# A change to a kernel

A Trainium2 kernel in Tile. Each change is traced through the code before it is run; then its result is given, and at the end why.

## The inputs

From the reference program:

~~~python
D_MODEL = 1024
BATCH = 1
SEQ = 1024
DEPTH = 2
CHUNK = 64
N_A = DEPTH // 2
N_B = DEPTH - N_A
GMLP_BLOCK = 128
GATE_DIM = 2 * D_MODEL
A_GROUPS = 8
A_GROUP_DIM = GATE_DIM // A_GROUPS
B_HEADS = 8
QK_NOPE = 128
QK_ROPE = 64
V_HEAD = 128
Q_LORA = 384
KV_LORA = 256
ROPE_THETA = 10000.0
Q_BLOCK = 128
D_FF = 4 * D_MODEL
EPS = 1e-6
kernel_name = "yoco_gmlp_mla_sqrelu_trunk"
_drawn_inputs = setup_inputs
def setup_inputs(seed: int = 0) -> dict:
    key = jax.random.key(seed)
    ks = jax.random.split(key, 24)
    def nrm(k, shape, fan_in, mult=1.0):
        return jax.random.normal(k, shape, jnp.float32) * (mult * fan_in ** -0.5)
    def gain(k, shape):
        return 1.0 + 0.05 * jax.random.normal(k, shape, jnp.float32)
    x = jax.random.normal(ks[0], (BATCH, SEQ, D_MODEL), jnp.float32)
    offset = jax.random.randint(ks[1], (BATCH, 1), 0, 4096, dtype=jnp.int32)
    positions = offset + jnp.arange(SEQ, dtype=jnp.int32)[None, :]
    return {
        "x": x,
        "positions": positions,
        "norm_mix_g": gain(ks[2], (DEPTH, D_MODEL)),
        "norm_mlp_g": gain(ks[3], (DEPTH, D_MODEL)),
        "a_w_in": nrm(ks[4], (N_A, D_MODEL, 2 * GATE_DIM), D_MODEL),
        "a_ln_v_g": gain(ks[5], (N_A, GATE_DIM)),
        "a_ln_v_b": 0.02 * jax.random.normal(ks[6], (N_A, GATE_DIM), jnp.float32),
        "a_w_s": nrm(ks[7], (N_A, A_GROUPS, GMLP_BLOCK, GMLP_BLOCK), GMLP_BLOCK, 0.5),
        "a_b_s": 1.0 + 0.1 * jax.random.normal(ks[8], (N_A, A_GROUPS, GMLP_BLOCK), jnp.float32),
        "a_w_out": nrm(ks[9], (N_A, GATE_DIM, D_MODEL), GATE_DIM),
        "b_w_q_a": nrm(ks[10], (N_B, D_MODEL, Q_LORA), D_MODEL),
        "b_q_norm_g": gain(ks[11], (N_B, Q_LORA)),
        "b_w_q_b": nrm(ks[12], (N_B, Q_LORA, B_HEADS * (QK_NOPE + QK_ROPE)), Q_LORA),
        "b_w_o": nrm(ks[13], (N_B, B_HEADS * V_HEAD, D_MODEL), B_HEADS * V_HEAD),
        "kv_src_norm_g": gain(ks[14], (D_MODEL,)),
        "kv_w_a": nrm(ks[15], (D_MODEL, KV_LORA + QK_ROPE), D_MODEL),
        "kv_a_norm_g": gain(ks[16], (KV_LORA,)),
        "kv_w_b": nrm(ks[17], (KV_LORA, B_HEADS * (QK_NOPE + V_HEAD)), KV_LORA),
        "mlp_w1": nrm(ks[18], (DEPTH, D_MODEL, D_FF), D_MODEL),
        "mlp_w2": nrm(ks[19], (DEPTH, D_FF, D_MODEL), D_FF, 0.5),
        "final_norm_g": gain(ks[20], (D_MODEL,)),
    }
def setup_inputs(seed=0):
    import zlib
    import numpy as np
    out = dict(_drawn_inputs(seed))
    spreads = {}
    factors = {'a_ln_v_g': 4.544,
     'a_ln_v_b': 8.0,
     'b_q_norm_g': 8.0,
     'kv_src_norm_g': 5.178,
     'kv_a_norm_g': 5.189}
    for name, (base, spread) in spreads.items():
        noise = np.random.default_rng([zlib.crc32(name.encode()), seed]).standard_normal(out[name].shape)
        drawn = base * np.exp(spread * noise) if base else spread * noise
        out[name] = __import__('jax').numpy.asarray(drawn.astype(out[name].dtype))
    for name, factor in factors.items():
        out[name] = (out[name] * factor).astype(out[name].dtype)
    return out
~~~

## The kernel

This version passes the check below. Parts that the changes do not touch are left out, as marked.

~~~python
import math
from contextlib import ExitStack
import concourse.bass as bass
import concourse.tile as tile
from concourse import mybir
from concourse.masks import make_identity
from concourse._compat import with_exitstack
F32 = mybir.dt.float32
F32R = mybir.dt.float32r
I32 = mybir.dt.int32
BF16 = mybir.dt.bfloat16
AF = mybir.ActivationFunctionType
# ... lines 13 to 15 left out
DRAM = bass.MemoryType.DRAM
P = 128
S = 1024
D = 1024
NT = S // P
# ... lines 21 to 38 left out
N_ST = 4
# ... lines 40 to 46 left out
    for _ in range(n):
# ... lines 48 to 54 left out
def trunk_kernel(ctx: ExitStack, tc: tile.TileContext, ins, out):
# ... lines 56 to 59 left out
    wrp = ctx.enter_context(tc.tile_pool(name="wrp", bufs=N_WR))
    stp = ctx.enter_context(tc.tile_pool(name="stp", bufs=N_ST))
    t2p = ctx.enter_context(tc.tile_pool(name="t2p", bufs=N_T2))
    dpool = ctx.enter_context(tc.tile_pool(name="dpool", bufs=1, space=DRAM))
    psp = ctx.enter_context(tc.tile_pool(name="psp", bufs=8, space=PSUM))
    uid = [0]
    def nm(s):
        uid[0] += 1
        return f"{s}{uid[0]}"
    def slot(shape, dt, name):
        return act.tile(shape, dt, tag="s", name=nm(name))
    def wslot(shape, dt, name):
        return wp.tile(shape, dt, tag="w", name=nm(name))
    def t2(shape, name, dt=F32):
        return t2p.tile(shape, dt, tag="t2", name=nm(name))
    def ps(name):
        return psp.tile([P, 512], F32, tag="ps", name=nm(name))
    def flat(ap):
        return ap.rearrange("p a b -> p (a b)")
    tmp = t2([P, 2, P], "tmp0")
# ... lines 80 to 87 left out
    rows = [
        ("mix0", ins["norm_mix_g"][0], 8), ("mix1", ins["norm_mix_g"][1], 8),
        ("mlp0", ins["norm_mlp_g"][0], 8), ("mlp1", ins["norm_mlp_g"][1], 8),
        ("lng", ins["a_ln_v_g"][0], 16), ("lnb", ins["a_ln_v_b"][0], 16),
        ("final", ins["final_norm_g"], 8), ("src", ins["kv_src_norm_g"], 8),
        ("qn", ins["b_q_norm_g"][0], 3), ("kvn", ins["kv_a_norm_g"], 2),
    ]
    nrow = sum(n for _, _, n in rows)
# ... lines 96 to 101 left out
    def load_gains(part):
        grow = t2([nrow, P], "grow")
        n0 = n1 = gcol[part[0][0]]
        for name, ap, n in part:
            nc.scalar.dma_start(grow[n1 - n0:n1 - n0 + n, :], ap.rearrange("(r p) -> r p", p=P))
            n1 += n
        gps = ps("gps")
        nc.tensor.transpose(gps[:, :n1 - n0], grow[:n1 - n0], ident[:n1 - n0, :n1 - n0])
# ... lines 110 to 116 stand in the diff
    load_gains(rows[:1])
    def gain(name, k):
        c = gcol[name] + k
        return gT[:, c:c + 1]
    def rsqrt(dst, src, mult, n):
        xx = cpool.tile([P, 8], F32, tag="rs_x", bufs=2, name=nm("rsx"))[:, :n]
        ii = cpool.tile([P, 8], I32, tag="rs_i", bufs=2, name=nm("rsi"))[:, :n]
        aa = cpool.tile([P, 8], F32, tag="rs_a", bufs=2, name=nm("rsa"))[:, :n]
        yy = cpool.tile([P, 8], F32, tag="rs_y", bufs=2, name=nm("rsy"))[:, :n]
        nc.vector.tensor_scalar(xx, src, mult, EPS, op0=ALU.mult, op1=ALU.add)
        nc.vector.tensor_scalar(ii, xx.bitcast(I32), 1, None, op0=ALU.logical_shift_right)
        nc.vector.tensor_scalar(yy.bitcast(I32), ii, -1.0, float(0x5F3759DF), op0=ALU.mult, op1=ALU.add)
        for it in range(3):
            nc.vector.scalar_tensor_tensor(aa, yy, -0.5, xx, op0=ALU.mult, op1=ALU.mult)
            nc.vector.tensor_tensor(aa, aa, yy, op=ALU.mult)
            nc.vector.scalar_tensor_tensor(dst if it == 2 else yy, aa, 1.5, yy, op0=ALU.add, op1=ALU.mult)
    def tok_sums(ssq, j, name):
        p = ps(name)
# ... lines 135 to 138 left out
    def bcast_rows(dst, col, j):
        pp = ps("bcp")
        for t in range(4):
            dg = cpool.tile([P, P], F32, tag="dg", bufs=2, name=nm("dg"))
            nc.scalar.mul(dg, ident, col[:, 4 * j + t:4 * j + t + 1])
            nc.tensor.matmul(pp[:, t * P:(t + 1) * P], lhsT=ones, rhs=dg, start=True, stop=True)
        nc.scalar.copy(dst[:, j * 512:(j + 1) * 512], pp)
    def split(hi, lo, src, eng=nc.vector):
        nc.scalar.copy(hi, src)
        eng.tensor_tensor(lo, src, hi.bitcast(F32), op=ALU.subtract)
    def split_gain(hi, lo, src, g):
        nc.scalar.mul(hi, src, g)
        nc.vector.scalar_tensor_tensor(lo, src, g, hi.bitcast(F32), op0=ALU.mult, op1=ALU.subtract)
# ... lines 152 to 165 stand in the diff
        return w
    newest = [None]
# ... lines 168 to 174 stand in the diff
    def load_rows(src, k_par, csl, pool=None):
        shape = [P, 4, csl.stop - csl.start]
        r = slot(shape, F32, "wr") if pool == "s" else wrp.tile(shape, F32, tag="wr", name=nm("wr"))
        nc.sync.dma_start(r, src[k_par][:, :, csl])
# ... lines 179 to 185 stand in the diff
            self.B, self.X = None, {}
        def __getitem__(self, n):
# ... lines 188 to 208 stand in the diff
        lo, hi = slice(0, P), slice(P, 2 * P)
        a, c = ps("a"), ps("c")
# ... lines 211 to 220 stand in the diff
        nc.scalar.copy(o11, a)
        prod(c, w_piece(S1), X[5], True)
        yield 5
# ... lines 224 to 230 stand in the diff
        nc.scalar.copy(o12, a)
        prod(c, w_piece(S2), X[3], False)
        yield 3
        nc.vector.tensor_tensor(o12, c, o12, op=ALU.add)
        finish(0, 1, o12, False)
        prod(a, w_piece(A21), X[7], False)
        yield 7
        nc.vector.tensor_tensor(o22, a, o22, op=ALU.add)
        finish(1, 1, o22, False)
        b = ps("b")
        prod(b, w_piece(A12), X[2], True)
        yield 2
        nc.vector.tensor_tensor(o11, b, o11, op=ALU.add)
        finish(0, 0, o11, False)
        prod(a, w_piece(A22), X[4], False)
        yield 4
        finish(1, 0, a, True)
    def run(g):
        for _ in g:
            pass
# ... lines 251 to 259 stand in the diff
    def rope_tables():
        import numpy as np
        pos = t2([NT, 2, P], "pos")
        pos_i = pos[:, 0].bitcast(I32)
        nc.sync.dma_start(pos_i, ins["positions"].rearrange("o (t p) -> (o t) p", p=P))
        nc.vector.tensor_copy(pos[:, 1], pos_i)
        pps = ps("pps")
        nc.tensor.transpose(pps[:, :NT], pos[:, 1], ident[:NT, :NT])
        posT = cpool.tile([P, NT], F32, name="posT")
        nc.vector.tensor_copy(posT, pps[:, :NT])
        invf = (THETA ** (-np.arange(0, DR, 2) / float(DR))).astype(np.float32)
        fr = slot([P, 4, NT * NF], F32, "rope_f")
        i2 = slot([P, 4, NT * NF], F32R, "rope_i")
        it, rr = i2[:, 0:2].bitcast(I32), i2[:, 2]
        ang, lo, acc, f = (fr[:, i] for i in range(4))
# ... lines 275 to 278 left out
        for t in range(NT):
# ... lines 280 to 282 left out
        hi = rr.bitcast(F32)
        nc.vector.tensor_tensor(lo, ang, hi, op=ALU.subtract)
        pieces = _inv_2pi_pieces(5)
        first = True
        for a, ps_ in ((hi, pieces[:5]), (lo, pieces[:4])):
            for c in ps_:
                nc.vector.tensor_scalar(it[:, 0], a, c, None, op0=ALU.mult)
                nc.vector.scalar_tensor_tensor(acc if first else f, a, c, it[:, 0], op0=ALU.mult, op1=ALU.subtract)
                if not first:
                    nc.vector.tensor_tensor(acc, acc, f, op=ALU.add)
# ... lines 293 to 301 left out
        nc.vector.tensor_scalar(f, acc, 0.25, None, op0=ALU.add)
        wrap(f)
        yield
        nc.scalar.activation(flat(sinT), acc, AF.Sin, scale=2.0 * math.pi)
        nc.scalar.activation(flat(cosT), f, AF.Sin, scale=2.0 * math.pi)
    def rope(dst, src, t0, nt, nh, eng=nc.vector):
# ... lines 308 to 310 left out
        for (p1, p2, op, d) in ((x1, x2, ALU.subtract, dst[:, :, :, 0:NF]), (x2, x1, ALU.add, dst[:, :, :, NF:DR])):
            tt = t2([P, 2, nt, nh, NF], "rt")
# ... lines 313 to 315 left out
    ssx = cpool.tile([P, NT], F32, name="ssx")
    rx = cpool.tile([P, NT], F32, name="rx")
    rbc = cpool.tile([P, S], F32, tag="rbc", name="rbc_u")
    raw0 = {}
    def x_half(j, xt):
        for i in range(2):
            raw0[i, j] = [slot([P, 2, 512], F32, "xr") for _ in range(2)]
            for pp in range(2):
                for p2 in range(2):
                    k = 2 * (2 * pp + p2) + i
                    pt = ps("xtp")
                    for t in range(4):
                        nc.tensor.transpose(pt[:, t * P:(t + 1) * P], xt[t][:, k * P:(k + 1) * P], ident)
                    if p2 == 0:
                        nc.scalar.copy(raw0[i, j][pp][:, p2], pt)
                    else:
                        nc.vector.tensor_copy(raw0[i, j][pp][:, p2], pt)
    def x_keep(j):
        for i in range(2):
            for pp in range(2):
                nc.sync.dma_start(h_d[0][i, j, pp], raw0[i, j][pp])
    def x_norm(j, xt):
        for t in range(4):
            junk = t2([P, D], "junk", BF16)
            nc.scalar.activation(junk, xt[t], AF.Square, accum_out=ssx[:, 4 * j + t:4 * j + t + 1])
        rsqrt(rx[:, 4 * j:4 * j + 4], ssx[:, 4 * j:4 * j + 4], 1.0 / D, 4)
    w_in = by_parity(ins["a_w_in"][0])
    def in_rows(a, csl):
        r = load_rows(w_in, a, csl)
        g = gT[:, gcol["mix0"] + a:gcol["mix0"] + 8:2].unsqueeze(2).broadcast_to([P, 4, 256])
        nc.gpsimd.tensor_tensor(r, r, g, op=ALU.mult)
        return r
    def v_rows(g2, m, a):
        c0 = GATE + g2 * 512 + m * 256
# ... lines 350 to 368 stand in the diff
        R = R_v if g2 == 0 else {(m, a): v_rows(g2, m, a) for a, m in ((0, 0), (1, 0), (0, 1), (1, 1))}
        def tok_prod(o, src, xq, first):
            w = [wslot([P, 4, 256], F32R, "wv") for _ in range(2)]
            split(w[0], w[1], src)
            for t in range(4):
# ... lines 374 to 380 stand in the diff
            return ap.rearrange("p (a b) -> p a b", b=256)
        def v_out(V, m, j, psum=None):
            for t in range(4):
                src = V[:, t, :] if psum is None else psum[t // 2][:, (t % 2) * 256:(t % 2 + 1) * 256]
                nc.scalar.activation(V[:, t, :], src, AF.Gelu, scale=rx[:, 4 * j + t:4 * j + t + 1])
                nc.vector.bn_stats(stats[:, 4 * j + t, 2 * g2 + m, :], V[:, t, :])
            nc.sync.dma_start(v_d[2 * g2 + m, j], V)
        a = [ps("va") for _ in range(2)]
        tok_prod(a, R[0, 0], X0[1], True)
        V11 = slot([P, 4, 256], F32, "V")
        for q in range(2):
            nc.scalar.copy(V11[:, 2 * q:2 * q + 2], bank(a[q]))
        b = [ps("vb") for _ in range(2)]
# ... lines 394 to 424 stand in the diff
        bcast_rows(rbc, rx, j)
    mv = cpool.tile([P, NT, 2], F32, name="mv")
    for t in range(NT):
        nc.vector.bn_aggr(mv[:, t, :], stats[:, t].rearrange("p g s -> p (g s)"))
    rstd = cpool.tile([P, NT], F32, name="rstd")
    rsqrt(rstd, mv[:, :, 1], 1.0, NT)
    def spatial(g):
        wsb = cpool.tile([P, 2, P], F32, tag="wsb", bufs=2, name=nm("wsb"))
        nc.sync.dma_start(wsb[:, 0], ins["a_w_s"][0, g])
        nc.sync.dma_start(wsb[:, 1], ins["a_b_s"][0, g:g + 1].broadcast_to([P, BLK]))
        nc.vector.memset(wsb[0:CHUNK, 0, CHUNK:BLK], 0.0)
        wps = ps("wsp")
        nc.tensor.transpose(wps[:, 0:P], wsb[:, 0], ident)
        wsT = cpool.tile([P, 2, P], F32R, tag="wsT", bufs=2, name=nm("wsT"))
        split(wsT[:, 0], wsT[:, 1], wps[:, 0:P])
        for part in range(2):
            nc.tensor.matmul(wps[:, P:2 * P], lhsT=onesr, rhs=wsT[:, part], start=part == 0, stop=part == 1)
        B2 = cpool.tile([P, 2, P], F32, tag="B2", bufs=2, name=nm("B2"))
        for m in range(2):
            nc.vector.scalar_tensor_tensor(B2[:, m, :], wps[:, P:2 * P], gain("lnb", 2 * g + m), wsb[:, 1],
                                           op0=ALU.mult, op1=ALU.add)
        return wsT, B2
    spat = [spatial(0)]
    for g in range(GROUPS):
        R = [in_rows(a, slice(g * 256, (g + 1) * 256)) for a in range(2)]
        wsT, B2 = spat.pop(0)
        if g + 1 < GROUPS:
            spat.append(spatial(g + 1))
        V = []
        for j in range(2):
            v = slot([P, 4, 256], F32, "V")
            nc.sync.dma_start(v, v_d[g, j])
            for t in range(4):
# ... lines 458 to 464 stand in the diff
                nc.vector.tensor_tensor(u, src, rbc[:, sl], op=ALU.mult)
            else:
                nc.vector.tensor_tensor(u, u, rbc[:, sl], op=ALU.mult)
            nc.scalar.activation(u, u, AF.Gelu)
            vh = wslot([P, 2, 4, P], F32R, "vh")
            split(vh[:, 0], vh[:, 1], V[j][:, :, m * P:(m + 1) * P], nc.gpsimd)
            sv = t2([P, 4, P], "sv")
            for q in range(2):
                pv = ps("svp")
                for t in range(2):
                    for vi in range(2):
                        nc.tensor.matmul(pv[:, t * 256:(t + 1) * 256], lhsT=vh[:, vi, 2 * q + t, :], rhs=flat(wsT),
                                         start=vi == 0, stop=vi == 1)
                pv = pv.rearrange("p (t w b) -> p t w b", t=2, w=2)
                sq = sv[:, 2 * q:2 * q + 2]
                nc.vector.scalar_tensor_tensor(sq, pv[:, :, 1], gain("lng", 2 * g + m),
                                               B2[:, m, :].unsqueeze(1).broadcast_to([P, 2, P]),
# ... lines 482 to 534 stand in the diff
                        nc.scalar.dma_start(hnext[i, j, m // 2][:, m % 2], hn)
# ... lines 536 to 604 stand in the diff
        if (i, p) == (0, 0):
            nc.scalar.activation(ssq[:, sl], hn, AF.Square)
        else:
            sq = t2([P, 512], "sq")
            nc.scalar.activation(sq, hn, AF.Square)
            nc.gpsimd.tensor_tensor(ssq[:, sl], ssq[:, sl], sq, op=ALU.add)
    def collector(gname):
        ssq = cpool.tile([P, S], F32, tag="ssq", name=nm("ssq"))
        order = {}
        def after(i, j, p, hn, x):
            if gname is None:
                nc.scalar.copy(x, hn)
            else:
                nc.scalar.mul(x, hn, gain(gname, 2 * p + i))
            first = order.setdefault(j, (i, p))
            squares(ssq, *((0, j, 0) if first == (i, p) else (1, j, 1)), hn)
        return ssq, after
    class Factors:
        def __init__(self, ssq):
            self.ssq = ssq
            self.r = cpool.tile([P, NT], F32, tag="r", bufs=1, name=nm("r"))
            self.rb = cpool.tile([P, S], F32, tag="rbc", name=nm("rbc"))
        def sums(self, q):
            rsqrt(self.r[:, 4 * q:4 * q + 4], tok_sums(self.ssq, q, "tsum"), 1.0 / D, 4)
        def bcast(self, q):
            bcast_rows(self.rb, self.r, q)
# ... lines 631 to 643 stand in the diff
                j = b ^ 1
                rj = rb[:, j * 512:(j + 1) * 512]
# ... lines 646 to 652 stand in the diff
            n = [next(g) for g in pair][0]
            with tc.issue_after(newest[0]):
                if n in (1, 6):
                    fac.sums(n // 6)
                if n in (3, 2):
                    fac.bcast(3 - n)
        for g in pair:
# ... lines 660 to 666 stand in the diff
        def __init__(self, wsrc, gname, cols, nlat, gn, tag, place):
            self.cols, self.nlat, self.gn, self.tag = cols, nlat, gn, tag
            self.wt = []
            for k in range(NK):
                r = t2([P, cols], tag + "wr")
                nc.sync.dma_start(r, wsrc[k * P:(k + 1) * P, :])
                w = {"wr": lambda: wrp.tile([P, 2, cols], F32R, tag="wr", name=nm("wl")),
                     "w": lambda: wslot([P, 2, cols], F32R, "wl"),
                     "s": lambda: slot([P, 2, cols], F32R, "wl")}[place[k]]()
                split_gain(w[:, 0], w[:, 1], r, gain(gname, k))
                self.wt.append(w)
            self.ss = cpool.tile([P, NT], F32, name=tag + "ss")
            self.rl = cpool.tile([P, NT], F32, name=tag + "rl")
            self.raw = {}
            self.T = [[None, None] for _ in range(nlat // P)]
        def rows(self, j, then=None):
            cols, nlat = self.cols, self.nlat
            for tt in range(4):
                t = 4 * j + tt
                if tt % 2 == 0:
                    self.raw[t // 2] = slot([P, 2, cols], F32, self.tag + "raw")
# ... lines 688 to 694 stand in the diff
                    then()
                rr = self.raw[t // 2][:, t % 2, :]
                nc.scalar.mul(rr, o, rh[:, t:t + 1])
                junk = t2([P, QL], "junk")
                nc.scalar.activation(junk[:, :nlat], rr[:, :nlat], AF.Square, accum_out=self.ss[:, t:t + 1])
        def normalise(self, j):
            nlat = self.nlat
            rsqrt(self.rl[:, 4 * j:4 * j + 4], self.ss[:, 4 * j:4 * j + 4], 1.0 / nlat, 4)
            for t in range(4 * j, 4 * j + 4):
                rr = self.raw[t // 2][:, t % 2, :nlat]
                nc.vector.tensor_scalar(rr, rr, self.rl[:, t:t + 1], None, op0=ALU.mult)
        def turn(self, j):
            for k in range(self.nlat // P):
                pt = ps("ltp")
                for t in range(4):
                    tb = 4 * j + t
                    nc.tensor.transpose(pt[:, t * P:(t + 1) * P], self.raw[tb // 2][:, tb % 2, k * P:(k + 1) * P], ident)
                self.T[k][j] = x = slot([P, 2, 512], F32R, self.tag + "T")
                split_gain(x[:, 0], x[:, 1], pt, gain(self.gn, k))
    kpe = []
    def rope_key(raw, j):
        kr = t2([P, 4, 1, DR], "kr")
        for q in range(2):
            rope(kr[:, 2 * q:2 * q + 2], raw[2 * j + q][:, :, KVL:KVL + DR].unsqueeze(2), 4 * j + 2 * q, 2, 1)
        kh = t2([P, 4, 2, DR], "kh", F32R)
        kl = t2([P, 4, 2, DR], "kl", F32R)
        for d in range(2):
            nc.vector.tensor_copy(kh[:, :, d, :], kr[:, :, 0, :])
            nc.vector.tensor_tensor(kl[:, :, d, :], kr[:, :, 0, :], kh[:, :, d, :].bitcast(F32), op=ALU.subtract)
        return kh, kl
    def rope_key_T(kx):
        kp = slot([P, 2, 512], F32R, "kpe")
        for part in range(2):
# ... lines 728 to 734 left out
    class RopeQueries:
        def __init__(self, hh, eng):
            self.eng = eng
            wa, wb = wslot([P, 2, 2, 4 * DR], F32R, "wqp"), wslot([P, 2, 2, 4 * DR], F32R, "wqp")
            self.w = [wa[:, 0], wa[:, 1], wb[:, 0]]
            for k in range(3):
                r = t2([P, 4, DR], "wqr")
                nc.sync.dma_start(r, wqb[:, k, 4 * hh:4 * hh + 4, DN:DN + DR])
                split(self.w[k][:, 0], self.w[k][:, 1], flat(r))
            self.out = [slot([P, S], F32R, "qpe") for _ in range(4)]
# ... lines 745 to 771 left out
        w = stp.tile([shape[0], 2] + shape[1:], F32R, tag="st", name=nm(name))
# ... lines 773 to 812 left out
            w = [stp.tile([P, 3, DN], F32R, tag="st", name=nm("wq")) for _ in range(2)]
# ... lines 814 to 816 left out
    def scores(h, jp, prob, half):
        kt, qt, qh = kts[h], qts[h], qpe[h]
        for i in (2 * jp + half,):
# ... lines 820 to 838 left out
            pr = wrp.tile([P, S], F32, tag="wr", name=nm("prob"))
# ... lines 840 to 842 left out
            if len(chunks) > 1:
                nc.vector.tensor_tensor(mx[:, 3:4], mx[:, 3:4], mx[:, 4:5], op=ALU.add)
            nc.vector.reciprocal(mx[:, 5:6], mx[:, 3:4])
            nc.vector.tensor_scalar(pr[:, :nk], pr[:, :nk], mx[:, 5:6], None, op0=ALU.mult)
            prob.append(pr)
    ofs = {}
    def turn(jp, prob):
        PT = []
        for g in range(jp + 1):
            pt = ps("ptp")
            blocks = [(0, 0), (0, 1), (1, 0), (1, 1)] if g < jp else [(0, 0), (0, 1), (1, 1)]
            for n, (b, ii) in enumerate(blocks):
# ... lines 855 to 858 left out
            split(x[:, 0, :n], x[:, 1, :n], pt[:, :n])
            PT.append(x)
        return PT
    def mix(h, jp, PT):
        vt = vts[h // 2]
        nkb = 2 * jp + 2
        vsl = slice((h % 2) * DV, (h % 2 + 1) * DV)
        po = ps("po")
        for kb in range(nkb):
            q0 = P if kb == nkb - 1 else 0
            c0 = 256 * (kb % 2)
            for ip, (vi, pi) in enumerate(PASSES):
                nc.tensor.matmul(po[:, q0:256], lhsT=vt[kb // 2][:, vi, kb % 2, vsl],
                                 rhs=PT[kb // 2][:, pi, c0:c0 + 256 - q0],
                                 start=(kb == 0 and ip == 0), stop=(kb == nkb - 1 and ip == 2))
        if (h, jp // 2) not in ofs:
            ofs[h, jp // 2] = [t2([P, 512], "of"), 0]
        of = ofs[h, jp // 2]
# ... lines 877 to 883 stand in the diff
    def first_half():
        for i in range(2):
            X2[i, 0] = quarter(raw2[i, 0])
        L["kv"] = Latent(ins["kv_w_a"], "src", KVL + DR, KVL, "kvn", "kv", ["s"] * 8)
    mlp(0, raw1, fac1, h_d[1], h_d[2], after2, raw2, rope_tables(), first_half)
# ... lines 889 to 891 left out
    lq = Latent(ins["b_w_q_a"][0], "mix1", QL, QL, "qn", "q", ["w"] * 4 + ["wr"] * 4)
    kv.rows(0, lambda: factors(0))
    for i in range(2):
        X2[i, 1] = quarter(raw2[i, 1])
    lq.rows(0)
    kx = rope_key(kv.raw, 0)
# ... lines 898 to 902 left out
    kx = rope_key(kv.raw, 1)
    kv.normalise(1)
    ckvT, cqT = kv.T, lq.T
    wv, wk, wk1 = values_w(0), keys_w(0), keys_w(1)
# ... lines 907 to 912 left out
    kts[0] = project(wk, ckvT, "kt")
# ... lines 914 to 921 left out
    steps = [(h, jp) for h in range(H) for jp in range(NT // 2)]
    prob = {st: [] for st in steps}
    scores(*steps[0], prob[steps[0]], 0)
    scores(*steps[0], prob[steps[0]], 1)
    rq.rotate(1)
    raw3 = {}
# ... lines 928 to 934 stand in the diff
        if n == 28:
            next(w_o)
        if nxt is None:
            next(w_o)
        if at == 3:
            PT = turn(jp, prob.pop((h, jp)))
        if nxt:
            scores(*nxt, prob[nxt], 0)
        if at < 3:
            PT = turn(jp, prob.pop((h, jp)))
        if nxt:
            scores(*nxt, prob[nxt], 1)
        mix(h, jp, PT)
        if n == 0:
            rq.turn(1)
        if h + 1 < H:
            if at == 0:
# ... lines 952 to 956 left out
            elif at == 1:
                if h % 2 == 1:
                    vts[h // 2 + 1] = values(w["v"])
            elif at == 2:
                qts[h + 1] = project(w["q"], cqT, "qt")
            elif h + 2 < H:
                w["k"] = keys_w(h + 2)
        if h == 1 and at == 3:
# ... lines 965 to 990 left out
    def after4(i, j, p, hn, x, half=None):
# ... lines 992 to 1036 left out
~~~

## The check

Each version is built for the chip and then run in the instruction-level simulator with its race detector on. The run must end, and the outputs must be finite and agree with the reference within bounds. A version can fail by a data race, a semaphore race, a deadlock, NaN or inf, wrong values, a read of memory that it has not written, or a refusal by the build. The simulator fills memory that was never written with NaN and refuses most reads of bytes that still belong to an earlier tile. Tile gives a tile its slot at its first write; tiles of one tag take their slots in the order in which the code first writes them, while other ready work may be reordered; a deadlock over slots is found when the kernel is built.

## Change 1, to the kernel above

~~~diff
--- before.py
+++ after.py
@@ -110,7 +110,7 @@
         nc.vector.tensor_copy(gT[:, n0:n1], gps[:, :n1 - n0])
     xin = ins["x"].rearrange("o (t p) d -> (o t) p d", p=P)
     xt = []
-    for t in range(4):
+    for t in range(4, NT):
         xx = slot([P, D], F32, "x")
         nc.sync.dma_start(xx, xin[t])
         xt.append(xx)
@@ -152,14 +152,14 @@
     PASSES = ((0, 0), (0, 1), (1, 0))
     def quarter(raw):
         q = []
-        for p in range(4):
-            x = slot([P, 2, 512], F32R, "xq")
-            split(x[:, 0], x[:, 1], raw[p // 2][:, p % 2])
-            q.append(x)
+        for r in raw:
+            x = [slot([P, 2, 512], F32R, "xq") for _ in range(2)]
+            split(flat(x[0]), flat(x[1]), flat(r))
+            q += [[part[:, p] for part in x] for p in range(2)]
         return q
-    def tsum(dst, a, b, op, engines=None):
-        for x, y, z, e in zip(dst, a, b, engines or (nc.vector, nc.vector)):
-            e.tensor_tensor(flat(x), flat(y), flat(z), op=op)
+    def tsum(dst, a, b):
+        for x, y, z in zip(dst, a, b):
+            nc.vector.tensor_tensor(flat(x), flat(y), flat(z), op=ALU.subtract)
     def w_piece(src):
         w = wslot([P, 2, 4, P], F32R, "w")
         split(w[:, 0], w[:, 1], src)
@@ -168,7 +168,7 @@
     def prod(o, w, xq, first):
         for p in range(4):
             for ip, (wi, xi) in enumerate(PASSES):
-                mm = nc.tensor.matmul(o, lhsT=w[:, wi, p, :], rhs=xq[p][:, xi, :],
+                mm = nc.tensor.matmul(o, lhsT=w[:, wi, p, :], rhs=xq[p][xi],
                                       start=first and p == 0 and ip == 0, stop=p == 3 and ip == 2,
                                       skip_group_check=True)
         newest[0] = mm.ins
@@ -179,7 +179,6 @@
         return r
     def by_parity(w):
         return w.rearrange("(p i q) c -> i q p c", i=2, q=P)
-    TENG = (nc.vector, nc.gpsimd)
     class Resident:
         def __init__(self, raw, flip):
             self.raw, self.flip = raw, flip
@@ -188,21 +187,21 @@
             f, raw = self.flip, self.raw
             if n not in self.X:
                 if n in (1, 2, 3):
-                    self.X[n] = quarter(raw[{1: (f, f), 2: (1 - f, f), 3: (1 - f, 1 - f)}[n]])
+                    self.X[n] = quarter(raw[{1: (0, f), 2: (1, f), 3: (1, 1 - f)}[n]])
                     return self.X[n]
                 if self.B is None:
-                    self.B = {(a, b): raw[(a ^ f, b ^ f)] for a in range(2) for b in range(2)}
+                    self.B = {(a, b): raw[(a, b ^ f)] for a in range(2) for b in range(2)}
                 B = self.B
                 if n == 5:
                     T1 = [slot([P, 2, 512], F32, "T1") for _ in range(2)]
-                    tsum(T1, B[0, 1], B[0, 0], ALU.subtract, TENG)
+                    tsum(T1, B[0, 1], B[0, 0])
                     B[0, 0] = T1
                 elif n == 6:
-                    tsum(B[0, 0], B[1, 1], B[0, 0], ALU.subtract, TENG)
+                    tsum(B[0, 0], B[1, 1], B[0, 0])
                 elif n == 7:
-                    tsum(B[0, 1], B[1, 1], B[0, 1], ALU.subtract, TENG)
+                    tsum(B[0, 1], B[1, 1], B[0, 1])
                 elif n == 4:
-                    tsum(B[0, 0], B[1, 0], B[0, 0], ALU.subtract, TENG)
+                    tsum(B[0, 0], B[1, 0], B[0, 0])
                 self.X[n] = quarter(B[0, 1] if n == 7 else B[0, 0])
             return self.X[n]
     def pair_block(X, R, finish):
@@ -211,10 +210,10 @@
         A11, A21, A12, A22 = R[0][:, :, lo], R[0][:, :, hi], R[1][:, :, lo], R[1][:, :, hi]
         w1 = w_piece(A11)
         S1 = stp.tile([P, 4, P], F32, tag="st", name=nm("S1"))
-        nc.gpsimd.tensor_tensor(S1, A21, A22, op=ALU.add)
+        nc.vector.tensor_tensor(S1, A21, A22, op=ALU.add)
         S2 = stp.tile([P, 4, P], F32, tag="st", name=nm("S2"))
-        nc.gpsimd.tensor_tensor(S2, S1, A11, op=ALU.subtract)
-        nc.gpsimd.tensor_tensor(A21, A11, A21, op=ALU.subtract)
+        nc.vector.tensor_tensor(S2, S1, A11, op=ALU.subtract)
+        nc.vector.tensor_tensor(A21, A11, A21, op=ALU.subtract)
         prod(a, w1, X[1], True)
         yield 1
         o11 = t2([P, 512], "o11")
@@ -224,7 +223,7 @@
         o22 = t2([P, 512], "o22")
         nc.scalar.copy(o22, c)
         w6 = w_piece(S2)
-        nc.gpsimd.tensor_tensor(S2, A12, S2, op=ALU.subtract)
+        nc.vector.tensor_tensor(S2, A12, S2, op=ALU.subtract)
         prod(a, w6, X[6], False)
         yield 6
         o12 = t2([P, 512], "o12")
@@ -251,9 +250,37 @@
     def scratch(n, name):
         return dpool.tile([n, 2, 2, 2, P, 2, 512], F32, name=name)
     h_d = [scratch(1, f"h_d{i}")[0] for i in range(4)]
-    y_d = [scratch(4, f"y_d{i}") for i in range(2)]
-    g_d = scratch(2, "g_d")
-    o_d = scratch(1, "o_d")
+    class Seven:
+        def __init__(self, nch, flip, name):
+            self.d = dpool.tile([nch, 7, 2, P, 2, 512], F32, name=name)
+            self.flip = flip
+            self.got = {}
+        def store(self, n, f, t):
+            nc.sync.dma_start(self.d[f // 4, n - 1, f % 4 // 2][:, f % 2], t)
+        def put(self, f, i, j, t):
+            b = j ^ self.flip
+            B = self.got.setdefault(f, {})
+            B[i, b] = t
+            if (i, b) != (0, 1):
+                self.store({(0, 0): 1, (1, 0): 2, (1, 1): 3}[i, b], f, t)
+            def minus(n, x, y, inplace=False):
+                t = x if inplace else t2([P, 512], f"T{n}")
+                nc.vector.tensor_tensor(t, x, y, op=ALU.subtract)
+                self.store(n, f, t)
+                B[n] = t
+            if 7 not in B and (0, 1) in B and (1, 1) in B:
+                minus(7, B[1, 1], B[0, 1])
+            if 5 not in B and 7 in B and (0, 0) in B:
+                minus(5, B[0, 1], B[0, 0], True)
+            if 6 not in B and 5 in B:
+                minus(6, B[1, 1], B[5], True)
+            if 4 not in B and 6 in B and (1, 0) in B:
+                minus(4, B[1, 0], B[6])
+            if 4 in B:
+                del self.got[f]
+    y_q = [Seven(4, 1, f"y_d{i}") for i in range(2)]
+    g_q = Seven(2, 1, "g_d")
+    o_q = Seven(1, 1, "o_d")
     NF = DR // 2
     cosT = cpool.tile([P, NT, NF], F32, name="cosT")
     sinT = cpool.tile([P, NT, NF], F32, name="sinT")
@@ -350,19 +377,19 @@
         return in_rows(a, slice(c0, c0 + 256))
     R_v = {(m, a): v_rows(0, m, a) for a, m in ((0, 0),)}
     xt2 = []
-    for t in range(4, NT):
+    for t in range(4):
         xx = slot([P, D], F32, "x")
         nc.sync.dma_start(xx, xin[t])
         xt2.append(xx)
     R_v.update({(m, a): v_rows(0, m, a) for a, m in ((1, 0), (0, 1), (1, 1))})
-    x_half(0, xt)
-    X0 = Resident(raw0, 0)
+    x_half(1, xt)
+    X0 = Resident(raw0, 1)
     X0[1], X0[2]
+    x_keep(1)
+    x_half(0, xt2)
     x_keep(0)
-    x_half(1, xt2)
-    x_keep(1)
-    x_norm(0, xt)
-    x_norm(1, xt2)
+    x_norm(1, xt)
+    x_norm(0, xt2)
     v_d = dpool.tile([GROUPS, 2, P, 4, 256], F32, name="v_d")
     stats = cpool.tile([P, NT, GROUPS, 6], F32, name="stats")
     for g2 in range(GROUPS // 2):
@@ -374,7 +401,7 @@
                 oo = o[t // 2][:, (t % 2) * 256:(t % 2 + 1) * 256]
                 for p in range(4):
                     for ip, (wi, xi) in enumerate(((0, 0), (1, 0), (0, 1))):
-                        nc.tensor.matmul(oo, lhsT=xq[p][:, xi, t * P:(t + 1) * P], rhs=w[wi][:, p, :],
+                        nc.tensor.matmul(oo, lhsT=xq[p][xi][:, t * P:(t + 1) * P], rhs=w[wi][:, p, :],
                                          start=first and t % 2 == 0 and p == 0 and ip == 0,
                                          stop=p == 3 and ip == 2, skip_group_check=True)
         def bank(ap):
@@ -394,31 +421,31 @@
         tok_prod(b, R[0, 1], X0[2], True)
         for q in range(2):
             nc.vector.tensor_tensor(V11[:, 2 * q:2 * q + 2], bank(b[q]), V11[:, 2 * q:2 * q + 2], op=ALU.add)
-        v_out(V11, 0, 0)
+        v_out(V11, 0, 1)
         S1 = wslot([P, 4, 256], F32, "vS1")
-        nc.gpsimd.tensor_tensor(S1, R[1, 0], R[1, 1], op=ALU.add)
+        nc.vector.tensor_tensor(S1, R[1, 0], R[1, 1], op=ALU.add)
         c = [ps("vc") for _ in range(2)]
         tok_prod(c, S1, X0[5], True)
         V22 = slot([P, 4, 256], F32, "V")
         for q in range(2):
             nc.scalar.copy(V22[:, 2 * q:2 * q + 2], bank(c[q]))
-        nc.gpsimd.tensor_tensor(S1, S1, R[0, 0], op=ALU.subtract)
+        nc.vector.tensor_tensor(S1, S1, R[0, 0], op=ALU.subtract)
         tok_prod(a, S1, X0[6], False)
         V12 = slot([P, 4, 256], F32, "V")
         for q in range(2):
             nc.scalar.copy(V12[:, 2 * q:2 * q + 2], bank(a[q]))
-        nc.gpsimd.tensor_tensor(R[0, 0], R[0, 0], R[1, 0], op=ALU.subtract)
+        nc.vector.tensor_tensor(R[0, 0], R[0, 0], R[1, 0], op=ALU.subtract)
         tok_prod(a, R[0, 0], X0[7], False)
         for q in range(2):
             nc.vector.tensor_tensor(V22[:, 2 * q:2 * q + 2], bank(a[q]), V22[:, 2 * q:2 * q + 2], op=ALU.add)
-        v_out(V22, 1, 1)
+        v_out(V22, 1, 0)
         tok_prod(a, R[1, 1], X0[4], False)
-        v_out(slot([P, 4, 256], F32, "V"), 1, 0, a)
-        nc.gpsimd.tensor_tensor(S1, R[0, 1], S1, op=ALU.subtract)
+        v_out(slot([P, 4, 256], F32, "V"), 1, 1, a)
+        nc.vector.tensor_tensor(S1, R[0, 1], S1, op=ALU.subtract)
         tok_prod(c, S1, X0[3], False)
         for q in range(2):
             nc.vector.tensor_tensor(V12[:, 2 * q:2 * q + 2], bank(c[q]), V12[:, 2 * q:2 * q + 2], op=ALU.add)
-        v_out(V12, 0, 1)
+        v_out(V12, 0, 0)
         if g2 == 0:
             load_gains(rows[1:])
     for j in range(2):
@@ -458,7 +485,8 @@
                 nc.vector.tensor_scalar(v[:, t, :], v[:, t, :], mv[:, 4 * j + t, 0:1], rstd[:, 4 * j + t:4 * j + t + 1],
                                         op0=ALU.subtract, op1=ALU.mult)
             V.append(v)
-        def gate(m, j, u, in_psum):
+        def gate(m, b, u, in_psum):
+            j = b ^ 1
             sl = slice(j * 512, (j + 1) * 512)
             if in_psum:
                 src, u = u, t2([P, 512], "u")
@@ -482,53 +510,55 @@
                                                op0=ALU.mult, op1=ALU.add)
                 nc.vector.scalar_tensor_tensor(sq, pv[:, :, 0], gain("lng", 2 * g + m), sq, op0=ALU.mult, op1=ALU.add)
             nc.vector.tensor_tensor(u, u, flat(sv), op=ALU.mult)
-            nc.sync.dma_start(g_d[g // 4, m, j, g % 4 // 2][:, g % 2], u)
+            g_q.put(g, m, j, u)
         run(pair_block(X0, R, gate))
-    def down(acc, y, nch, wsrc, hprev, hnext, after, order=(1, 2, 5, 6, 7, 4, 3), last=None, rpool=(None, "s"),
-             halves=False):
+    GIVES = {1: ((0, 0),), 2: ((0, 0),), 5: ((1, 1), (0, 1)), 6: ((0, 1),), 7: ((1, 1),), 4: ((1, 0),), 3: ((0, 1),)}
+    def down(acc, y, wsrc, hprev, hnext, after, order=(1, 2, 5, 3, 6, 7, 4), last=None, halves=False):
         waiting = []
-        def load_acc(i, j):
+        nch, flip = y.d.shape[0], y.flip
+        chained = order.index(3) == order.index(5) + 1
+        gives = dict(GIVES)
+        if chained:
+            gives[5] = ((1, 1),)
+        ends = {c: max((order.index(n), n) for n in gives if c in gives[n])[1] for c in ((0, 0), (0, 1), (1, 0), (1, 1))}
+        def load_acc(i, b):
+            j = b ^ flip
             acc[i, j] = [slot([P, 2, 512], F32, "acc") for _ in range(2)]
             for pp in range(2):
                 nc.sync.dma_start(acc[i, j][pp], hprev[i, j, pp])
         def flush():
             while waiting:
                 after(*waiting.pop(0))
+        lo, hi = slice(0, P), slice(P, 2 * P)
         for ch in range(nch):
             wk = by_parity(wsrc[ch * 1024:(ch + 1) * 1024])
-            B, R = {}, []
-            def loadB(i, j):
-                B[i, j] = []
+            R = {}
+            def loadQ(n):
+                q = []
                 for pp in range(2):
                     r = slot([P, 2, 512], F32, "yr")
-                    nc.sync.dma_start(r, y[ch, i, j, pp])
-                    B[i, j].append(r)
-            def loadR(m):
-                R.append([load_rows(wk, a, slice(m * 256, (m + 1) * 256), rpool[m // 2]) for a in range(2)])
-            loadB(0, 0)
-            loadR(0)
-            if ch == 0:
-                load_acc(0, 0)
-            loadR(1)
-            loadB(*((1, 0) if order[1] == 2 else (0, 1)))
-            loadR(2)
-            loadR(3)
+                    nc.sync.dma_start(r, y.d[ch, n - 1, pp])
+                    q.append(r)
+                return q
+            def loadR(m, a):
+                R[m, a] = load_rows(wk, a, slice(m * 256, (m + 1) * 256), None if a else "s")
+            Q = {order[0]: loadQ(order[0])}
+            for m in range(4):
+                loadR(m, 0)
+                if ch == 0 and m == 1:
+                    load_acc(0, 0)
+            Q[order[1]] = loadQ(order[1])
+            for m in range(4):
+                loadR(m, 1)
             if ch == 0:
                 yield
-            def load_rest():
-                if ch == 0:
-                    load_acc(1, 1)
-                    load_acc(0, 1)
-                loadB(*((0, 1) if order[1] == 2 else (1, 0)))
-                loadB(1, 1)
-                if ch == 0:
-                    load_acc(1, 0)
-            lo, hi = slice(0, P), slice(P, 2 * P)
             a = [ps("da") for _ in range(4)]
-            def put(i, j, m, src, last):
+            S, c = {}, {}
+            def put(i, b, m, src, final):
+                j = b ^ flip
                 x = acc[i, j][m // 2][:, m % 2]
                 flush()
-                if last and ch == nch - 1:
+                if final and ch == nch - 1:
                     hn = t2([P, 512], "hn")
                     nc.vector.tensor_tensor(hn, src, x, op=ALU.add)
                     if hnext is not None:
@@ -536,69 +566,56 @@
                     waiting.append((i, j, m, hn, x))
                 else:
                     nc.vector.tensor_tensor(x, src, x, op=ALU.add)
-            for n in order:
+            def piece(n, m):
+                A11, A21, A12, A22 = R[m, 0][:, :, lo], R[m, 0][:, :, hi], R[m, 1][:, :, lo], R[m, 1][:, :, hi]
                 if n == 5:
-                    tsum(B[0, 0], B[0, 1], B[0, 0], ALU.subtract, TENG)
-                elif n == 6:
-                    tsum(B[0, 0], B[1, 1], B[0, 0], ALU.subtract, TENG)
-                elif n == 7:
-                    tsum(B[0, 1], B[1, 1], B[0, 1], ALU.subtract, TENG)
-                elif n == 4:
-                    tsum(B[1, 0], B[1, 0], B[0, 0], ALU.subtract, TENG)
-                xq = quarter(B[{2: (1, 0), 7: (0, 1), 4: (1, 0), 3: (1, 1)}.get(n, (0, 0))])
-                if halves and ch == nch - 1 and n == 3:
-                    ws, os = [], []
-                    for m in range(4):
-                        A12 = R[m][1][:, :, lo]
-                        nc.gpsimd.tensor_tensor(A12, A12, R[m][0][:, :, lo], op=ALU.subtract)
-                        ws.append(w_piece(A12))
-                        os.append(ps("dc"))
+                    S[m] = stp.tile([P, 4, P], F32, tag="st", name=nm("S"))
+                    nc.vector.tensor_tensor(S[m], A21, A22, op=ALU.add)
+                    w = w_piece(S[m])
+                    nc.vector.tensor_tensor(S[m], S[m], A11, op=ALU.subtract)
+                    return w
+                if n == 7:
+                    nc.vector.tensor_tensor(A21, A11, A21, op=ALU.subtract)
+                elif n == 3:
+                    nc.vector.tensor_tensor(A12, A12, S[m], op=ALU.subtract)
+                return w_piece({1: A11, 2: A12, 3: A12, 4: A22, 6: S[m] if m in S else None, 7: A21}[n])
+            for at, n in enumerate(order):
+                xq = quarter(Q.pop(n))
+                if at + 2 < len(order):
+                    Q[order[at + 2]] = loadQ(order[at + 2])
+                if halves and ch == nch - 1 and at == len(order) - 1:
+                    ws = [piece(n, m) for m in range(4)]
                     for half in range(2):
                         sl = slice(half * 256, (half + 1) * 256)
                         for m in range(4):
                             for p in range(4):
                                 for ip, (wi, xi) in enumerate(PASSES):
-                                    nc.tensor.matmul(os[m][:, sl], lhsT=ws[m][:, wi, p, :], rhs=xq[p][:, xi, sl],
-                                                     start=half == 0 and p == 0 and ip == 0, stop=p == 3 and ip == 2,
-                                                     skip_group_check=True)
+                                    nc.tensor.matmul(a[m][:, sl], lhsT=ws[m][:, wi, p, :], rhs=xq[p][xi][:, sl],
+                                                     start=False, stop=p == 3 and ip == 2, skip_group_check=True)
                             flush()
-                            x = acc[0, 1][m // 2][:, m % 2, sl]
+                            x = acc[1, flip][m // 2][:, m % 2, sl]
                             hn = t2([P, 256], "hn")
-                            nc.vector.tensor_tensor(hn, os[m][:, sl], x, op=ALU.add)
-                            waiting.append((0, 1, m, hn, x, half))
+                            nc.vector.tensor_tensor(hn, a[m][:, sl], x, op=ALU.add)
+                            waiting.append((1, flip, m, hn, x, half))
                     break
                 for m in range(4):
-                    A11, A21, A12, A22 = R[m][0][:, :, lo], R[m][0][:, :, hi], R[m][1][:, :, lo], R[m][1][:, :, hi]
-                    if n == 5:
-                        S1 = stp.tile([P, 4, P], F32, tag="st", name=nm("S1"))
-                        nc.gpsimd.tensor_tensor(S1, A21, A22, op=ALU.add)
-                        nc.gpsimd.tensor_tensor(A21, A11, A21, op=ALU.subtract)
-                        nc.gpsimd.tensor_tensor(A11, S1, A11, op=ALU.subtract)
-                    elif n == 3:
-                        nc.gpsimd.tensor_tensor(A12, A12, A11, op=ALU.subtract)
-                    w = w_piece({1: A11, 2: A12, 6: A11, 7: A21, 4: A22, 3: A12}.get(n) if n != 5 else S1)
-                    o = a[m] if n in (1, 6, 7, 4) else ps("dc")
-                    prod(o, w, xq, n not in (6, 7, 4))
-                    if n == 1:
-                        put(0, 0, m, o, False)
-                    elif n == 2:
-                        put(0, 0, m, o, True)
-                    elif n == 5:
-                        put(1, 1, m, o, False)
-                        put(0, 1, m, o, False)
-                    elif n == 6:
-                        put(0, 1, m, o, False)
-                    elif n == 7:
-                        put(1, 1, m, o, True)
-                    elif n == 4:
-                        put(1, 0, m, o, True)
+                    w = piece(n, m)
+                    if n in (1, 6, 7, 4):
+                        o = a[m]
+                    elif n == 3 and chained:
+                        o = c[m]
                     else:
-                        put(0, 1, m, o, True)
-                    if last is not None and ch == nch - 1 and n == order[-1] and m == 1:
+                        o = c[m] = ps("dc")
+                    prod(o, w, xq, n in (1, 2, 5) or (n == 3 and not chained))
+                    for i, b in gives[n]:
+                        put(i, b, m, o, ends[i, b] == n)
+                    if last is not None and ch == nch - 1 and at == len(order) - 1 and m == 1:
                         last()
                 yield
-                if n == 1:
-                    load_rest()
+                if ch == 0 and at == 0:
+                    load_acc(1, 1)
+                    load_acc(0, 1)
+                    load_acc(1, 0)
         flush()
     def squares(ssq, i, j, p, hn):
         sl = slice(j * 512, (j + 1) * 512)
@@ -631,13 +648,13 @@
     ssq1, after1 = collector("mlp0")
     fac1 = Factors(ssq1)
     raw1 = {}
-    run(down(raw1, g_d, 2, ins["a_w_out"][0], h_d[0], h_d[1], after1))
+    run(down(raw1, g_q, ins["a_w_out"][0], h_d[0], h_d[1], after1))
     def mlp(l, raw, fac, hprev, hnext, after, acc, between=iter(()), last=None, halves=False):
         w1 = by_parity(ins["mlp_w1"][l])
         X = Resident(raw, 1)
         rb = fac.rb
         def block(f):
-            R = [load_rows(w1, a ^ 1, slice(f * 256, (f + 1) * 256)) for a in range(2)]
+            R = [load_rows(w1, a, slice(f * 256, (f + 1) * 256)) for a in range(2)]
             def relu2(m, b, z, in_psum):
                 if f > 1:
                     next(between, None)
@@ -646,7 +663,7 @@
                 y = t2([P, 512], "y") if in_psum else z
                 nc.vector.scalar_tensor_tensor(y, z, 0.0, rj, op0=ALU.max, op1=ALU.mult)
                 nc.scalar.activation(y, y, AF.Square)
-                nc.sync.dma_start(y_d[l][f // 4, m, j, f % 4 // 2][:, f % 2], y)
+                y_q[l].put(f, m, j, y)
             return pair_block(X, R, relu2)
         pair = block(0), block(1)
         for _ in range(7):
@@ -660,7 +677,7 @@
             run(g)
         for f in range(2, DFF // 256):
             run(block(f))
-        run(down(acc, y_d[l], 4, ins["mlp_w2"][l], hprev, hnext, after, last=last, halves=halves))
+        run(down(acc, y_q[l], ins["mlp_w2"][l], hprev, hnext, after, last=last, halves=halves))
     rh = cpool.tile([P, NT], F32, name="rh")
     X2, raw2 = {}, {}
     class Latent:
@@ -688,7 +705,7 @@
                 o = ps("lps")[:, :cols]
                 for k in range(NK):
                     for ip, (wi, xi) in enumerate(((0, 0), (1, 0), (0, 1))):
-                        nc.tensor.matmul(o, lhsT=X2[k % 2, j][k // 2][:, xi, tt * P:(tt + 1) * P],
+                        nc.tensor.matmul(o, lhsT=X2[k % 2, j][k // 2][xi][:, tt * P:(tt + 1) * P],
                                          rhs=self.wt[k][:, wi, :],
                                          start=k == 0 and ip == 0, stop=k == NK - 1 and ip == 2)
                 if tt == 0 and then is not None:
@@ -877,7 +894,7 @@
         nc.scalar.copy(of[0][:, (jp % 2) * 256:(jp % 2 + 1) * 256], po[:, :256])
         of[1] += 1
         if of[1] == 2:
-            nc.scalar.dma_start(o_d[0, h % 2, jp // 2, h // 4][:, h // 2 % 2], of[0])
+            o_q.put(h // 2, h % 2, jp // 2, of[0])
     kts, qts, vts, qpe = {}, {}, {}, []
     ssq2, after2 = collector(None)
     L = {}
@@ -928,7 +945,7 @@
     w = {}
     ssq3, after3 = collector("mlp1")
     fac3 = Factors(ssq3)
-    w_o = down(raw3, o_d, 1, ins["b_w_o"][0], h_d[2], h_d[3], after3, (1, 5, 2, 6, 7, 4, 3), rpool=("s", "s"))
+    w_o = down(raw3, o_q, ins["b_w_o"][0], h_d[2], h_d[3], after3, (1, 5, 3, 6, 7, 2, 4))
     for n, (h, jp) in enumerate(steps):
         at = n % 4
         nxt = steps[n + 1] if n + 1 < len(steps) else None
~~~

### Trace

1. The diff, hunk by hunk.
- `xt` now loads tokens 4..7 first (tag "s").
- `quarter` makes hi/lo tiles per raw pair. `tsum` runs on VectorE. `prod` indexes `xq[p][xi]`.
- `Resident` flips only the token half.
- `pair_block` moves its weight sums from GpSimd to VectorE.
- `y_d`, `g_d` and `o_d` become `Seven` objects (`dpool`, `[nch, 7, 2, P, 2, 512]`), with extra "t2" tiles T7 and T4.
- The x halves are swapped, with `X0 = Resident(raw0, 1)`. The `v_out` half indices are swapped.
- `gate` sets `j = b ^ 1` and calls `g_q.put`.
- `down` is rewritten: it reads products by number, with tags "yr", "s", "wr", "st" and "ps".
- The callers change. `mlp` loads parity `a` instead of `a ^ 1`, and `relu2` calls `y_q[l].put`.
- `Latent.rows` indexes `[xi][:, ...]`. `mix` calls `o_q.put`. `w_o` takes the order `(1, 5, 3, 6, 7, 2, 4)`.

2. `quarter`. For `r` of shape [P, 2, 512], `flat(r)` is [P, 1024], and so is each flat tile of `x`. `q += [[part[:, p] for part in x] ...]` gives four entries, each a [hi, lo] pair of [P, 512]. `xq[p][xi]` is therefore legal in `prod`, `tok_prod` and `Latent.rows`. Index p = 2*pair + p2 agrees with `k = 2 * (2 * pp + p2) + i`. This closes.

3. Engine moves. Do the sums now on VectorE keep legal operands? S1, S2, A21 and A12 are SBUF tiles with 128 partitions starting at partition 0, so their quadrants agree. They are Tile operations, so the semaphores follow the engine. This closes.

4. Algebra of `Resident` with f = 1. Product 1 uses raw[0, 1], 2 uses raw[1, 1], and 3 uses raw[1, 0]. B[a, b] = raw[a, b ^ 1]. So B00 = raw[0, 1], B10 = raw[1, 1] and B11 = raw[1, 0], which agrees. The parity is no longer flipped, and `load_rows(w1, a, ...)` drops its flip accordingly. At `X0[1], X0[2]` only raw0[0, 1] and raw0[1, 1] are needed, and `x_half(1, xt)` has written them from tokens 512..1023. The v outputs: C11 has b = 0, hence j = 1, and `v_out(V11, 0, 1)` agrees; V22 (b = 1) goes to j = 0, the PSUM block to j = 1, and V12 to j = 0. `x_norm(1, xt)` fills columns 4..7. This closes.

5. `Seven.put` in the order of `pair_block`: (0,1), (1,1), (0,0), (1,0).
- (0,1) is kept and not stored.
- (1,1) stores 3, then T7 = B11 - B01.
- (0,0) stores 1, then T1 = B01 - B00 in B01's tile, then T2 = B11 - T1 in B11's tile. The earlier store DMA reads B11 first, and Tile tracks that write-after-read.
- (1,0) stores 2, then T4 = B10 - T2.
All seven products are written once per f. The factors of `piece` match: 5 with A21 + A22, 6 with S - A11, 7 with A11 - A21, 3 with A12 - S, 4 with A22.

6. Accumulation in `down`, order (1, 2, 5, 3, 6, 7, 4). `chained` is true: product 3 adds onto `c[m]` holding P5, after 5 alone has been put to (1,1), so (0,1) gains P5 + P3 on n = 3. Product 6 adds onto a = P1 for (0,1), 7 gives (1,1), 4 gives (1,0), and (0,0) gains P1 and P2. The totals are correct. `ends` gives 2 for (0,0), 6 for (0,1), 7 for (1,1) and 4 for (1,0). In the `halves` branch, the last product is 4, accumulated onto `a[m]` with start=False, and it targets acc[1, flip], that is b = 0. This closes.

7. Live "t2" tiles. With two blocks interleaved, o11, o22 and o12 of both blocks are live, and T7 adds one at its first write. That is 7 against 6 before. N_T2 is among the left-out lines, so this stays undecided.

8. Who writes each product before `down` reads it? For `g_q` and `y_q`, `run(down(...))` starts after every `put`, so nothing is read early. For `o_q` the generator is started at `if n == 28: next(w_o)`, which stands before `mix(h, jp, PT)` of that trip. Step n = 28 is h = 7, jp = 0.

9. What runs up to the first yield? `Q = {order[0]: loadQ(order[0])}`, the m loop, `Q[order[1]] = loadQ(order[1])`, a second m loop, then `if ch == 0: yield`. With order (1, 5, 3, ...) this issues reads of product 1 and product 5. Each `loadQ` reads `y.d[ch, n - 1, pp]` for pp = 0, 1, both columns of the [P, 2, 512] block. At pp = 1 those columns belong to f = 2 and f = 3.

10. Product 1 of f = 3: flip is 1, and `o_q.put(h // 2, h % 2, jp // 2, ...)` with h = 6, jp = 3 gives i = 0, j = 1, b = 0, so product 1 is stored. That is n = 27, before n = 28. This read is covered.

11. Product 5 of f = 3: its operands are B01 (h = 6, jp = 1, n = 25) and B00 (n = 27), both from head 6. Does the store happen at n = 27? The guard is `if 5 not in B and 7 in B and (0, 0) in B`. Key 7 appears only under `(0, 1) in B and (1, 1) in B`. (1,1) for f = 3 means i = 1, b = 1, j = 0: head 7 with `of[1] == 2` at jp = 1, which is n = 29. So at n = 27 key 7 is absent, and product 5 is not stored.

12. Hence at n = 28 the DMA from `o_q.d[0, 4, 1]` covers the 512 columns of f = 3, which nothing has written yet. The store follows at n = 29 in program order. Tile takes dependencies from traced order, so it makes that later store wait for the read instead of the reverse. No other store targets the region: `minus(5, ...)` runs once per f, and `dpool` has one tile of this name. The old code read `loadB(0, 1)` here, an even-head block finished at n = 27.

13. The effect: the "yr" tile's half for f = 3 receives unwritten DRAM. In the code `quarter` takes it, for P5 and so for blocks (1,1) and (0,1). The filler there is NaN.

14. Weighing. The early read of product 5 is certain on every schedule, because program order fixes it. The t2 count is only possible trouble, on an unseen constant. The forecast is a read of DRAM bytes never written, whose visible sign would be NaN from the simulator's fill.

Verdict before the run: it reads memory that it has not written, or goes out of bounds (chance of passing: 4 in 100).

### Result

The version deadlocked.

~~~text
DeadlockException: Deadlock detected!
Tile prob2364_14710 (needed by I-14711, InstActivation from kernel.py::858) is waiting for a slot of tag 'wr' of pool 'wrp' (bufs=4); all of that tag's slots are held by wr2358_14692, wr2359_14694, wr2360_14696, wr2361_14698.
If the tiles on a line above must be live at the same time, raise bufs= for their tag or give some of them another tag.
  line 1050, in kernel: with tile.TileContext(nc, schedule_with_timeline_sim=True) as tc:
~~~

## Trying a fix

Tag 'wr' has 4 buffers; wr2358 to wr2361 are the four tiles that `loadR(m, 1)` takes before the first yield of `w_o`. Their readers run only when `w_o` resumes. That first `next(w_o)` stands at n == 28, while steps 29 to 31 still need `pr` tiles of the same tag, such as prob2364. The line with `None if a else "s"` set this off: the old call kept all rows in "s" by `rpool=("s", "s")`. A repair must return that choice to `w_o`. Two more slips lie behind it. Steps 11 and 12 show product 5 read at n = 28 and stored at n = 29, so the start belongs at 30. Product 3 also overwrites A12 before product 2 uses it; product 2 is complete only at n = 31, so both must move later in the order.

~~~diff
--- before.py
+++ after.py
@@ -514,5 +514,5 @@
         run(pair_block(X0, R, gate))
     GIVES = {1: ((0, 0),), 2: ((0, 0),), 5: ((1, 1), (0, 1)), 6: ((0, 1),), 7: ((1, 1),), 4: ((1, 0),), 3: ((0, 1),)}
-    def down(acc, y, wsrc, hprev, hnext, after, order=(1, 2, 5, 3, 6, 7, 4), last=None, halves=False):
+    def down(acc, y, wsrc, hprev, hnext, after, order=(1, 2, 5, 3, 6, 7, 4), last=None, halves=False, rpool=None):
         waiting = []
         nch, flip = y.d.shape[0], y.flip
@@ -542,5 +542,5 @@
                 return q
             def loadR(m, a):
-                R[m, a] = load_rows(wk, a, slice(m * 256, (m + 1) * 256), None if a else "s")
+                R[m, a] = load_rows(wk, a, slice(m * 256, (m + 1) * 256), rpool if a else "s")
             Q = {order[0]: loadQ(order[0])}
             for m in range(4):
@@ -946,9 +946,9 @@
     ssq3, after3 = collector("mlp1")
     fac3 = Factors(ssq3)
-    w_o = down(raw3, o_q, ins["b_w_o"][0], h_d[2], h_d[3], after3, (1, 5, 3, 6, 7, 2, 4))
+    w_o = down(raw3, o_q, ins["b_w_o"][0], h_d[2], h_d[3], after3, (1, 5, 6, 7, 2, 3, 4), rpool="s")
     for n, (h, jp) in enumerate(steps):
         at = n % 4
         nxt = steps[n + 1] if n + 1 < len(steps) else None
-        if n == 28:
+        if n == 30:
             next(w_o)
         if nxt is None:
~~~

No `w_o` row then takes a 'wr' slot. Its prefetch holds 14 tiles of tag "s", the old count, and two steps later. Products 1 and 5 are stored by n = 29, as is product 6, which is read at n = 31. With 3 after 5, 6, 7 and 2, the unchained path gives every block its terms and leaves A12 intact for product 2. Each S[m] lives longer, within the 4 'st' slots. The left-out driver and the "t2" count remain the risk. Chance of passing: 82 in 100.

The patched version passed the check.

The run confirms the patched version in the simulator (it was not run on a chip), not the `n == 30` or order hunk alone. The patch cures the deadlock; it gives up two trips of prefetch and, in `w_o`, chaining 3 onto 5. "both must move later in the order" is false: product 2 moves from sixth to fifth, only 3 later. "A repair must return that choice to `w_o`" is too strict: the message also names more `bufs=` for the tag. Loosening product 5's guard in `Seven.put` alone would not allow the earlier start, since `minus(5, B[0, 1], B[0, 0], True)` overwrites the tile that product 7 still needs.

## Why change 1 failed

The `pool` argument of `load_rows` decides the pool, and with it whose slots a paused generator keeps. The old `rpool=("s", "s")` kept the rows of `w_o` away from `pr`. The rule comes from the message: a tag whose slots are all held by tiles that must stay live has none for the next tile. The last reads of those rows, in products 2 and 4, also need blocks of head 7, which follow from the remaining probabilities.

On a chip. The build stops while the instructions are being ordered, so no program exists and nothing reaches a chip.

The trace in hindsight. Step 9 states nothing false but misses the fault. It runs to the first yield but calls the weight loads "the m loop" and "a second m loop" and follows only `loadQ`. Step 1 lists the new order of `w_o` without the lost `rpool=("s", "s")`. Counting `None if a else "s"` over four m fills the tag, and `scores` draws from it in the call six lines after that `next(w_o)`. Step 1 is also wrong to list "yr" as a tag: `loadQ` calls `slot`, so "yr" is only a name and those tiles have tag "s".

Steps 11 and 12 hold from the code, but no run showed that early read: the first build stopped before it, and the patched version starts `w_o` at n = 30, after the store.

Step 5 tries only the `put` order of `pair_block`, and step 6 only the default order of `down`. Their sums hold there, but step 5's "The factors of `piece` match" was not tried under the order that `w_o` passes. There product 3 overwrites A12 before product 2 reads it, a wrong value that no run showed. The patched version puts product 2 before product 3.

To carry over. When a change alters which tags a generator paused between other work takes its tiles from, or how many it takes, count the tiles of each tag it holds at the pause, and what the work between takes from that tag, against the tag's slots. Try each operand overwrite under every order that a caller passes.
